# A change to a kernel

A Trainium2 kernel in raw Bass. Each change is traced through the code before it is run; then its result is given, and at the end why.

## The inputs

From the reference program:

~~~python
D_MODEL = 1024
BATCH = 1
SEQ = 128
DEPTH = 2
DEC_BATCH = 1
DEC_SEQ = 512
PAST_LEN = 128
GRID_W = 64
POS_BASE = 10000.0
N_EVEN = (DEPTH + 1) // 2
N_ODD = DEPTH // 2
N_DIR = 2
A_HEADS = 12
A_HEAD_DIM = 64
D_A = A_HEADS * A_HEAD_DIM
DECAY_LORA = 64
AAA_LORA = 64
GATE_LORA = 128
B_GROUPS = 4
B_GROUP_DIM = 64
D_B = B_GROUPS * B_GROUP_DIM
D_C = 512
CONV_WIDTH = 31
D_HEADS = 4
D_HEAD_DIM = 128
D_D = D_HEADS * D_HEAD_DIM
CHUNK = 128
N_EXPERTS = 16
D_EXPERT = 1024
EC_FACTOR = 2
RMS_EPS = 1e-6
LN_EPS = 1e-5
GN_EPS = 64e-5
kernel_name = 'hybrid_rwkv7_fnet_conformer_gmlp_ec_moe_diffusion_step'
~~~

The reference program's inputs, by name, type and shape:

~~~text
x_prompt: float32 [1, 128, 1024]
x_sample: float32 [1, 512, 1024]
state_wkv: float32 [1, 1, 2, 12, 64, 64]
c: float32 [1, 1024]
c_ctx: float32 [1024]
mod_w: float32 [2, 1024, 6144]
mod_b: float32 [2, 6144]
norm_mix: float32 [2, 1024]
norm_ffn: float32 [2, 1024]
final_norm: float32 [1024]
ev_w_in: float32 [1, 1024, 2560]
ev_w_out: float32 [1, 1024, 1024]
ev_mu_rkv: float32 [1, 3, 768]
ev_mu_wag: float32 [1, 3, 1024]
ev_w0: float32 [1, 2, 768]
ev_w1: float32 [1, 2, 1024, 64]
ev_w2: float32 [1, 2, 64, 768]
ev_a0: float32 [1, 2, 768]
ev_a1: float32 [1, 2, 1024, 64]
ev_a2: float32 [1, 2, 64, 768]
ev_g1: float32 [1, 1024, 128]
ev_g2: float32 [1, 128, 768]
ev_k_k: float32 [1, 768]
ev_k_a: float32 [1, 768]
ev_r_k: float32 [1, 12, 64]
ev_gn_w: float32 [1, 768]
ev_gn_b: float32 [1, 768]
od_w_in: float32 [1, 1024, 2048]
od_w_out: float32 [1, 1024, 1024]
od_conv_w: float32 [1, 31, 512]
od_conv_b: float32 [1, 512]
od_cln_g: float32 [1, 512]
od_cln_b: float32 [1, 512]
od_vln_g: float32 [1, 512]
od_vln_b: float32 [1, 512]
od_w_s: float32 [1, 4, 128, 128]
od_b_s: float32 [1, 4, 128]
moe_router: float32 [2, 1024, 16]
moe_router_b: float32 [2, 16]
moe_w_gate: float32 [2, 16, 1024, 1024]
moe_w_up: float32 [2, 16, 1024, 1024]
moe_w_down: float32 [2, 16, 1024, 1024]
~~~

## The kernel

This version passes the check below. Parts that the changes do not touch are left out, as marked.

~~~python
from contextlib import ExitStack, contextmanager
import numpy as np
import concourse.bass as bass
from concourse import mybir
ALU = mybir.AluOpType
ACT = mybir.ActivationFunctionType
AX = mybir.AxisListType
F32 = mybir.dt.float32
F32R = mybir.dt.float32r
U8 = mybir.dt.uint8
U32 = mybir.dt.uint32
P = 128
D = 1024
KC = D // P
# ... lines 15 to 37 left out
for _name, _w in (("ident", 128), ("headones", 128), ("rsel", 16), ("dft64", 256), ("posrow", 32), ("poscol", 256), ("tri", 1024), ("eye64", 64), ("sel", 20)):
# ... lines 39 to 49 left out
def build(nc, t):
    ctx = ExitStack()
    with ctx:
# ... lines 53 to 56 left out
        def sem(name):
            if name.startswith(("slab", "act_done", "dve_done", "pool_done", "sp_done", "pe_done", "swdma")):
                if name not in lasting:
                    lasting[name] = ctx.enter_context(nc.semaphore(name))
                return lasting[name]
            if name not in passing:
                passing[name] = scope[-1].enter_context(nc.semaphore(name))
            return passing[name]
# ... lines 65 to 84 left out
        ps = ctx.enter_context(nc.psum_tensor("ps", [P, 8, 512], F32))
# ... lines 86 to 107 left out
        def turn_sums(pe, q=3):
            pe.wait_ge(sem("xsums_copied"), 1).then_inc(sem("xsums_copied"), -1)
            for tt in range(NT):
                last = pe.matmul(token_sums(q)[:, tt:tt + 1], h[:, 4, tt * P:(tt + 1) * P], C("rsel")[:, 0:1], start=True, stop=True)
            return last
        def keep_busy(pe, bank, n):
            for _ in range(n):
                pe.matmul(ps[:, bank, 0:P], ident, ident, start=True, stop=True)
# ... lines 116 to 118 left out
        def C(name):
            lo, hi = CST[name]
            return cst[:, lo:hi] if hi <= NKEEP else work["tables"][:, lo - NKEEP:hi - NKEEP]
        class Carve:
# ... lines 123 to 125 left out
            def __call__(self, *shape, parts=P):
                n = int(np.prod(shape))
                ap = self.area[0:parts, self.at:self.at + n]
# ... lines 129 to 135 left out
        ident = C("ident")
        for name in [f"slab{n}" for n in range(8)] + ["slab_free"] + ["act_done", "dve_done", "pool_done", "sp_done", "pe_done"]:
            sem(name)
        act_done, dve_done, pool_done, sp_done = (sem(e + "_done") for e in ("act", "dve", "pool", "sp"))
# ... lines 140 to 210 left out
                    if n is not None:
                        scale_x(dve, l, n)
                        dve.wait_ge(sem("h_prompt"), KC).then_inc(sem("h_prompt"), -KC)
                    else:
                        dve.wait_ge(sem("spread"), 1).then_inc(sem("spread"), -1)
                        for c in range(KC):
                            dve.scalar_tensor_tensor(h[:, c], x[:, c], V("final", c, c + 1), pair(0), ALU.mult, ALU.mult).then_inc(sem("final_ready"), 1)
                @block.sync
                def _(sp):
                    if n is None:
                        yv = t["yT"].rearrange("(c p) n -> p c n", p=P)
                        for c in range(0, KC, 2):
                            sp.wait_ge(sem("final_ready"), 2).then_inc(sem("final_ready"), -2)
                            sp.dma_start(yv[:, c:c + 2], h[:, c:c + 2]).then_inc(sem("y_out"), 16)
                        sp.wait_ge(sem("y_out"), 64).then_inc(sem("y_out"), -64)
                        return
                    if prefetch:
                        prefetch(sp)
        PAIR0 = (NT * 2 * 2 * 4 * P + NT * 2 * 2 * 2 * HD + NT * 2 * 2 * HD, NT * 2 * 2 * 4 * P + NT * 2 * 2 * 2 * HD + NT * 2 * 2 * HD + KC * 3 * P + 2 * P)
        wqkv = t["ev_w_in"][:, 0:2304].rearrange("(c p) (s q n) -> q s p c n", p=P, s=3, q=HP)
        wlow = t["lora2"].rearrange("s p (q n) -> q p s n", q=HP)
        def first_weights():
            cv = Carve(PAIR0[0])
            return cv(KC, 3, P), cv(2, P)
        def load_pair0(sp):
            win, w2 = first_weights()
# ... lines 237 to 243 stand in the diff
            return Carve(RING * 4 * 1024 + 2 * NP)(KC, 62)
        def mod_rows():
            return work["mix"][:, 0:HP].rearrange("p c n -> p (c n)")[:, 0:D]
        def load_mods(sp, n):
            sp.wait_ge(sem("slab_free"), 1).then_inc(sem("slab_free"), -1)
            l, part, k = n // 12, n // 2 % 6, n % 2
            sp.dma_start(mod_ring()[:, n % RING], t["mod_w"][l, k * 512:(k + 1) * 512, part * D:(part + 1) * D].rearrange("(c p) n -> p c n", p=P)).then_inc(sem(f"slab{n % RING}"), 16)
        def mod_slab(pe, n):
            k, i = n % 2, n // 2 - (EARLY if n >= 2 * EARLY else 0)
            first, final = n in (0, 2 * EARLY), n in (2 * EARLY - 1, 2 * PARTS - 1)
            if n == 2 * EARLY:
                pe.wait_ge(sem("mod_read"), 1).then_inc(sem("mod_read"), -1)
            pe.wait_ge(sem(f"slab{n % RING}"), 16).then_inc(sem(f"slab{n % RING}"), -16)
            for b in range(2):
                for q in range(4):
                    last = pe.matmul(ps[32 * q:32 * q + 32, 6 + b], mod_wide()[:, 4 * k + q, 30 - 2 * i:62 - 2 * i], mod_ring()[:, n % RING, q, b * 512:(b + 1) * 512],
                                    start=first, stop=final, tile_position=(0, 32 * q))
# ... lines 261 to 284 stand in the diff
                                        bcast(V(g, 8 * l, 8 * l + 8), 2, 2), ALU.add, ALU.mult).then_inc(dve_done, 1)
            dve.wait_ge(dve_done, 1).then_inc(dve_done, -1)
        def opening():
            mix, lora = work["mix"], work["lora"]
            cv = Carve()
            ring = cv(RING, 4, 1024)
            dfp = cv(2, NP)
            wide = cv(KC, 62)
            th = cv(KC, 2)
            cv = Carve(PAIR0[1])
            w1 = cv(KC, 3, P)
            wu = cv(KC, 256)
            utok = cv(NT, 2, 2, P)
            dfs = cv(4, 2, NS)
            xm = (lora, cv(3, T))
            dh = cv(2, T)
            spare = mix[:, 0:HP].rearrange("p c n -> p (c n)")
            ufeat = spare[:, D:D + 2 * T].rearrange("p (m n) -> p m n", m=2)
            m32 = spare[:, D + 2 * T:D + 2 * T + LEVELS * 4 * HD]
            dft64 = C("dft64")
            halves = ((0, NS), (NS, T))
            SUMS = 2
            with stage() as block:
                @block.sync
                def _(sp):
                    sp.sem_inc(sem("slab_free"), RING)
                    sp.dma_start(vec[:, :], t["vec"]).then_inc(sem("vec_in"), 16)
                    sp.dma_start(cst[:, :], t["cst"][:, 0:NKEEP]).then_inc(sem("const_in"), 16)
                    sp.dma_start(work["tables"][:, :], t["cst"][:, NKEEP:]).then_inc(sem("const_in"), 16)
                    sp.dma_start(x[:, :, :], t["xT"].rearrange("(c p) n -> p c n", p=P)).then_inc(sem("x_in"), 16)
                    for n in range(HERE):
                        load_mods(sp, n)
                        if n == 3:
                            sp.dma_start(wu, t["ev_w_in"][:, 3 * 768:].rearrange("(c p) n -> p c n", p=P)).then_inc(sem("wu_in"), 16)
                        if n == 5:
                            sp.dma_start(dfs, t["dft_s"].rearrange("p (c k n) -> p c k n", c=4, k=2)).then_inc(sem("dft_in"), 16)
                            sp.dma_start(dfp, t["dft_p"].rearrange("p (k n) -> p k n", k=2)).then_inc(sem("dft_in"), 16)
                        if n == 7:
                            sp.dma_start(w1, t["lora1"].rearrange("(c p) (s n) -> p c s n", p=P, s=3)).then_inc(sem("w1_in"), 16)
                        if n == 9:
                            sp.dma_start(m32, t["m8"]).then_inc(sem("m8_in"), 16)
                        if n == 11:
# ... lines 327 to 333 stand in the diff
                def _(pool):
                    pool.memset(mean1024[:, :], 1.0 / D).then_inc(pool_done, 1)
                    pool.memset(mean512[:, :], 1.0 / 512).then_inc(pool_done, 1)
                    pool.memset(ones[:, :], 1.0).then_inc(pool_done, 1)
                    for n, v in enumerate((RMS_EPS, LN_EPS, GN_EPS)):
                        pool.memset(eps[:, n:n + 1], v).then_inc(pool_done, 1)
                    pool.wait_ge(pool_done, 6).then_inc(pool_done, -6)
                    pool.wait_ge(sem("const_in"), 32).then_inc(sem("const_in"), -32)
                    pool.sem_inc(sem("ident_in"), 1)
                    pool.wait_ge(sem("x_in"), 16).then_inc(sem("x_in"), -16)
                    row = C("posrow").rearrange("p (c r) -> p c r", c=4)
                    col = C("poscol").rearrange("p (c w) -> p c w", c=4)
                    for c in range(KC):
                        g = x[:, c, 0:NS].rearrange("p (r w) -> p r w", w=64)
                        pos = bcast(row[:, c], 2, 64) if c < 4 else bcast(col[:, c - 4], 1, 8)
                        pool.tensor_tensor(g, g, pos, ALU.add).then_inc(pool_done, 1)
                        pool.wait_ge(pool_done, 1).then_inc(pool_done, -1)
                        pool.sem_inc(sem("x_ready"), 1)
                    pool.sem_inc(sem("x_final"), 1)
                    pool.wait_ge(sem("m8_in"), 16).then_inc(sem("m8_in"), -16)
                    pool.tensor_copy(work["m8"][:, :, :, :].rearrange("p l z n -> p (l z n)"), m32).then_inc(pool_done, 1)
                    pool.wait_ge(pool_done, 1).then_inc(pool_done, -1)
                @block.tensor
                def _(pe):
                    def channels(c):
                        pe.wait_ge(sem("h_sample"), 1).then_inc(sem("h_sample"), -1)
                        pe.wait_ge(sem("h_prompt"), 1).then_inc(sem("h_prompt"), -1)
# ... lines 361 to 388 left out
                    mod_slab(pe, 0)
                    mod_slab(pe, 1)
                    pe.wait_ge(sem("ident_in"), 1).then_inc(sem("ident_in"), -1)
                    sum_x(pe, 0, SUMS)
                    sum_x(pe, 1, SUMS)
                    turn_sums(pe, SUMS).then_inc(sem("ms_ready"), 1)
                    mod_slab(pe, 2)
                    mod_slab(pe, 3)
                    spread_rates(pe)
                    mod_turn(pe, EARLY)
                    pe.wait_ge(sem("wu_in"), 16).then_inc(sem("wu_in"), -16)
                    for c in range(KC):
                        channels(c)
                        if c % 2:
                            mod_slab(pe, 4 + c // 2)
                    pe.wait_ge(sem("u_sbuf"), 1).then_inc(sem("u_sbuf"), -1)
                    for tt in range(NT):
                        along_width(tt)
                    mod_slab(pe, 8)
                    pe.wait_ge(sem("utok_copied"), 2).then_inc(sem("utok_copied"), -2)
                    pe.wait_ge(sem("dft_in"), 32).then_inc(sem("dft_in"), -32)
                    along_tokens(0)
                    mod_slab(pe, 9)
                    mod_slab(pe, 10)
                    along_tokens(1)
                    mod_slab(pe, 11)
                    pe.wait_ge(sem("w1_in"), 16).then_inc(sem("w1_in"), -16)
# ... lines 416 to 421 stand in the diff
                        act.wait_ge(act_done, 1).then_inc(act_done, -1)
                        for name in names:
                            act.sem_inc(sem(name), 1)
                    act.wait_ge(sem("vec_in"), 16).then_inc(sem("vec_in"), -16)
                    act.activation(th, V("cond").rearrange("p (c r) -> p c r", r=2), ACT.Tanh, scale=0.5).then_inc(act_done, 1)
                    done("th")
                    for m in range(KC):
                        square_x(act, m)
                    copy_sums(act, SUMS)
                    act.wait_ge(sem("ms_ready"), 1).then_inc(sem("ms_ready"), -1)
                    root_rates(act, SUMS)
                    copy_rows(act)
                    for c in range(KC):
                        act.wait_ge(sem("scaled"), 1).then_inc(sem("scaled"), -1)
                        act.activation(h[:, c, 0:NS], h[:, c, 0:NS], ACT.Identity, scale=gain[:, 0, c, 0:1], bias=mod[:, 0, 0, c, 0:1]).then_inc(act_done, 1)
                        done("h_sample", "h_mixed")
                    act.wait_ge(sem("u_ready"), 1).then_inc(sem("u_ready"), -1)
                    for m in range(2):
                        act.activation(ufeat[:, m], pair(1 + m), ACT.Copy).then_inc(act_done, 1)
                    act.wait_ge(act_done, 2).then_inc(act_done, -2)
                    act.sem_inc(sem("u_sbuf"), 1)
                    for tt in range(NT):
                        act.wait_ge(sem("utok_ready"), 1).then_inc(sem("utok_ready"), -1)
                        act.activation(utok[:, tt].rearrange("p m k n -> p (m k n)"), ps[:, tt % 2], ACT.Copy).then_inc(sem("utok_copied"), 1)
                    for m in range(2):
                        act.wait_ge(sem("fourier_ready"), 1).then_inc(sem("fourier_ready"), -1)
# ... lines 448 to 453 left out
                def _(dve):
# ... lines 455 to 486 left out
                    take_mods(dve, 0, EARLY)
# ... lines 488 to 512 left out
        def even_heads():
# ... lines 514 to 549 left out
            headones = C("headones")
            eye64 = C("eye64")
            tri = C("tri").rearrange("p (z n) -> p z n", z=2)
# ... lines 553 to 558 left out
            CORNERS = ((0, 2, 0), (2, NT, 1))
            NZ = LEVELS * NT
            s0f = s0.rearrange("p z t n -> p (z t) n")
            usf = us.rearrange("p z t n -> p (z t) n")
            halves = ((0, NS), (NS, T))
            Q, K, VV = 0, 1, 2
            QUERY_ENDS = (0, 3, NT)
            def cells_of(ap, j):
                return ap[:, j:NT + ST - j:NT + ST - 1 - 2 * j]
            steps = [[(0, j), (1, ST - 1 - j)] + ([(0, ST), (1, ST)] if j == 0 else []) for j in range(ST)]
            with stage() as block:
                @block.sync
                def _(sp):
                    wv, w2v = wqkv, wlow
                    stv = t["state"].rearrange("z q p v -> q p z v")
                    outv = t["st_out"].rearrange("z q p v -> q p z v")
                    def load_vectors(i):
                        sp.dma_start(hpv, t["hpv"][bass.ds(i, 1)].rearrange("a p n -> p (a n)")).then_inc(sem("hpv_in"), 16)
                    def load_weights(i):
                        for s in (K, Q, VV):
                            sp.dma_start(win[:, :, s], wv[bass.ds(i, 1), s].rearrange("a p c n -> p (a c) n")).then_inc(sem("win_in"), 16)
                        sp.dma_start(w2, w2v[bass.ds(i, 1), :, 0:2].rearrange("a p s n -> p (a s) n")).then_inc(sem("win_in"), 16)
                    def load_gate(i):
                        sp.dma_start(wg, w2v[bass.ds(i, 1), :, 2].rearrange("a p n -> p (a n)")).then_inc(sem("wg_in"), 16)
                    def load_state(i):
                        sp.dma_start(stin, stv[bass.ds(i, 1)].rearrange("a p z v -> p (a z) v")).then_inc(sem("state_in"), 16)
# ... lines 585 to 591 stand in the diff
                    with sp.Fori(0, HP - 1) as i:
                        sp.wait_ge(sem("hpv_free"), 1).then_inc(sem("hpv_free"), -1)
                        load_vectors(i + 1)
                        sp.wait_ge(sem("win_free"), 1).then_inc(sem("win_free"), -1)
                        load_weights(i + 1)
                        sp.wait_ge(sem("state_free"), 1).then_inc(sem("state_free"), -1)
                        load_state(i + 1)
                        sp.wait_ge(sem("sout_ready"), 1).then_inc(sem("sout_ready"), -1)
                        sp.dma_start(outv[bass.ds(i, 1)].rearrange("a p z v -> p (a z) v"), sout).then_inc(sem("state_out"), 16)
                        sp.wait_ge(sem("state_out"), 16).then_inc(sem("state_out"), -16)
                        sp.sem_inc(sem("sout_free"), 1)
                        sp.wait_ge(sem("wg_free"), 1).then_inc(sem("wg_free"), -1)
                        load_gate(i + 1)
                    sp.wait_ge(sem("hpv_free"), 1).then_inc(sem("hpv_free"), -1)
                    sp.wait_ge(sem("win_free"), 1).then_inc(sem("win_free"), -1)
                    load_out(sp, 0, t["ev_w_out"])
                    sp.wait_ge(sem("state_free"), 1).then_inc(sem("state_free"), -1)
                    sp.wait_ge(sem("sout_ready"), 1).then_inc(sem("sout_ready"), -1)
                    sp.dma_start(outv[HP - 1], sout).then_inc(sem("state_out"), 16)
                    sp.wait_ge(sem("mat_free"), 1).then_inc(sem("mat_free"), -1)
                    for q in range(1, 4):
                        load_out(sp, q, t["ev_w_out"])
                    sp.wait_ge(sem("wg_free"), 1).then_inc(sem("wg_free"), -1)
                    sp.wait_ge(sem("state_out"), 16).then_inc(sem("state_out"), -16)
                @block.tensor
                def _(pe):
                    HALF = ((0, HD), (HD, P))
                    def slot_read(n=1):
# ... lines 620 to 668 left out
                    def old_state(j, bank):
                        pe.wait_ge(sem("s0_ready"), 1).then_inc(sem("s0_ready"), -1)
                        for q, (z, tt) in enumerate(steps[j]):
                            pe.matmul(ps[:, bank, q * P:(q + 1) * P], ar[:, z, tt, 0], s0[:, z, tt], start=True, stop=False)
                            for hh in range(2):
                                lo, hi = hh * HD, hh * HD + HD
                                last = pe.matmul(ps[:, bank, q * P + lo:q * P + hi], mat[:, tt, z, hh, 2], vtok[:, tt, lo:hi], start=False, stop=hh == 1)
                        last.then_inc(sem("r_ready"), 1)
                    def heads(following):
                        n = 0
                        for tt in range(NT):
                            if tt in QUERY_ENDS[:-1]:
                                pe.wait_ge(sem("feat_ready"), 1).then_inc(sem("feat_ready"), -1)
                            for z in range(2):
                                if n == 2:
                                    pe.wait_ge(sem("ymean_read"), 1).then_inc(sem("ymean_read"), -1)
# ... lines 685 to 759 left out
                        def corner(g):
                            upto("yw_copied", NZ - NT + g + 1)
                            first, end, bank = CORNERS[g >= CORNERS[1][0]]
                            for hh in range(2):
                                for z, (lo, hi) in enumerate(HALF):
                                    at = (g - first) * P + hh * HD
                                    last = pe.matmul(ps[lo:hi, bank, at:at + HD], yw[lo:hi, g, 0, hh], invT(g, z, hh, lo, hi), start=True, stop=True)
                            if g == end - 1:
                                last.then_inc(sem("corner_ready"), 1)
                        for q in range(NZ + 2):
# ... lines 770 to 775 left out
                            if q == NZ:
                                if following:
# ... lines 778 to 784 left out
                            if following and q == 2:
                                take_weights()
                            if following and q % 3 == 2 and q < 3 * KC:
# ... lines 788 to 791 left out
                        if following:
# ... lines 793 to 797 left out
                        for j, cells in enumerate(steps):
                            if j:
                                old_state(j, 6)
                                if following:
# ... lines 802 to 808 left out
                            if following:
                                ahead(3 * j + 1)
                            if not following:
# ... lines 812 to 821 left out
                            if not following:
                                keep_busy(pe, 5, 5)
                            if following:
                                ahead(3 * j + 2)
                        for tt in range(NT):
                            for z in range(2):
                                last = pe.matmul(pair(3)[:, tt * P:(tt + 1) * P], s0[:, z, tt], ar[:, z, tt, 1], start=z == 0, stop=False)
                            if following and tt + 1 in QUERY_ENDS[1:]:
# ... lines 830 to 833 left out
                                    pe.matmul(pair(3)[lo:hi, tt * P:(tt + 1) * P], us[:, z, tt, lo:hi], mat[:, tt, z, hh, 1], start=False, stop=False)
                                for hh in range(2):
                                    lo, hi = hh * HD, hh * HD + HD
                                    last = pe.matmul(pair(3)[lo:hi, tt * P:(tt + 1) * P], vtok[:, tt, lo:hi], mat[:, tt, z, hh, 3], start=False, stop=z == 1)
                        last.then_inc(sem("y_ready"), 1)
                        if following:
                            slot_read()
                        pe.wait_ge(sem("wg_in"), 16).then_inc(sem("wg_in"), -16)
                        for a, b in halves:
                            last = pe.matmul(pair(0)[:, a:b], wg, lora[:, 2, a:b], start=True, stop=True)
                        last.then_inc(sem("gate_ready"), 1)
                        pe.wait_ge(sem("y_sbuf"), 1).then_inc(sem("y_sbuf"), -1)
                        for a, b in halves:
                            last = pe.matmul(pair(2)[:, a:b], headones, ysb[:, a:b], start=True, stop=True)
                        last.then_inc(sem("ymean_ready"), 1)
                        if not following:
                            y_variance()
                            pe.wait_ge(sem("slab0"), 16).then_inc(sem("slab0"), -16)
                            for c in EARLY_OUT:
                                out_chunk(pe, 0, c, c == 0, False)
                            pe.wait_ge(sem("ymean_read"), 1).then_inc(sem("ymean_read"), -1)
                            for c in EARLY_OUT:
                                out_chunk(pe, 1, c, c == 0, False)
                    def slabs(a, b):
                        for n in range(a, b):
                            mod_slab(pe, n)
# ... lines 860 to 886 stand in the diff
                    heads(False)
                @block.scalar
                def _(act):
                    def done(*names):
                        act.wait_ge(act_done, 1).then_inc(act_done, -1)
                        for name in names:
                            act.sem_inc(sem(name), 1)
                    def copy_raw(s, q, *names):
                        act.wait_ge(sem("e_ready"), 1).then_inc(sem("e_ready"), -1)
                        if s == VV:
                            act.wait_ge(sem("r_shifted"), 1).then_inc(sem("r_shifted"), -1)
                        act.activation(raw[:, place[s]], pair(q), ACT.Copy).then_inc(act_done, 1)
                        done("raw_ready", "e_read", *names)
                    def decay_tanh(z, lw=lw, q=None):
                        if z == 0:
                            act.wait_ge(sem("hv_act"), 1).then_inc(sem("hv_act"), -1)
                        act.wait_ge(sem("e_ready"), 1).then_inc(sem("e_ready"), -1)
                        act.activation(lw[z], pair(1 - z if q is None else q), ACT.Tanh, scale=0.5, bias=hv[:, 12 + z:13 + z]).then_inc(act_done, 1)
                        done("e_read", "lw_ready")
                    def icl_tanh(z, q, *names):
                        act.wait_ge(sem("e_ready"), 1).then_inc(sem("e_ready"), -1)
                        if z == 0:
                            act.wait_ge(sem("k_shifted"), 1).then_inc(sem("k_shifted"), -1)
                        act.activation(icl[z], pair(q), ACT.Tanh, scale=0.5, bias=hv[:, 14 + z:15 + z]).then_inc(act_done, 1)
                        done("e_read", "icl_ready", *names)
                    def rel_done():
# ... lines 913 to 926 left out
                    def copy_r(j, bank):
                        act.wait_ge(sem("r_ready"), 1).then_inc(sem("r_ready"), -1)
                        n = len(steps[j])
                        act.activation(rs[:, 0:n], ps[:, bank, 0:n * P].rearrange("p (u n) -> p u n", u=n), ACT.Copy).then_inc(act_done, 1)
# ... lines 931 to 943 left out
                    def heads(following):
# ... lines 945 to 955 left out
                        for u in range(NZ):
# ... lines 957 to 959 left out
                            if u == 3 * KC:
                                act.wait_ge(sem("tail_done"), 1).then_inc(sem("tail_done"), -1)
                                if following:
                                    copy_raw(K, 0)
                        for first, end, bank in CORNERS:
                            n = end - first
                            act.wait_ge(sem("corner_ready"), 1).then_inc(sem("corner_ready"), -1)
                            act.activation(mat[0:HD, first:end, 0, :, 0, HD:P], ps[0:HD, bank, 0:n * P].rearrange("p (t h n) -> p t h n", t=n, h=2), ACT.Copy).then_inc(act_done, 1)
                            act.activation(mat[HD:P, first:end, 1, :, 0, 0:HD], ps[HD:P, bank, 0:n * P].rearrange("p (t h n) -> p t h n", t=n, h=2), ACT.Copy).then_inc(act_done, 1)
                            act.wait_ge(act_done, 1).then_inc(act_done, -1)
                            done("corner_copied")
                        if following:
                            decay_tanh(0, q=2)
                        for j, cells in enumerate(steps):
                            if j:
                                copy_r(j, 6)
                            if following and j == 1:
# ... lines 977 to 986 left out
                            if following:
# ... lines 988 to 997 left out
                        if following:
# ... lines 999 to 1001 left out
                        done("y_sbuf", *(() if following else ("mat_free",)))
                        if following:
# ... lines 1004 to 1010 left out
                        if not following:
# ... lines 1012 to 1021 left out
                    copy_raw(Q, 1)
                    icl_tanh(0, 1)
                    copy_raw(VV, 0)
                    icl_tanh(1, 1, "win_free")
                    copy_rows(act)
                    act.wait_ge(sem("ahead_done"), 1).then_inc(sem("ahead_done"), -1)
                    act.sem_inc(sem("gate_read"), 1)
                    act.sem_inc(sem("gate_copied"), 1)
                    copy_bonus()
                    act.activation(ysq, rkv[:, VV], ACT.Square).then_inc(act_done, 1)
                    done("ysq_ready")
                    for i in range(HP - 1):
                        heads(True)
                    heads(False)
                @block.gpsimd
                def _(pool):
                    pool.memset(s0, 0.0).then_inc(pool_done, 1)
                    pool.memset(gnv, 0.0).then_inc(pool_done, 1)
                    pool.wait_ge(pool_done, 2).then_inc(pool_done, -2)
                    pool.sem_inc(sem("s0_zero"), 1)
                    with pool.Fori(0, HP) as i:
                        for s in (K, Q, VV):
                            src, out = raw[:, place[s]], shf[:, place[s]]
                            pool.wait_ge(sem("raw_ready"), 1).then_inc(sem("raw_ready"), -1)
                            pool.tensor_tensor(out[:, 1:T - 1], src[:, 0:T - 2], src[:, 2:T], ALU.add).then_inc(pool_done, 1)
                            pool.wait_ge(pool_done, 1).then_inc(pool_done, -1)
                            pool.tensor_copy(out[:, 0:NS + 1:NS], src[:, 1:NS + 2:NS]).then_inc(pool_done, 1)
                            pool.tensor_copy(out[:, NS - 1:T:NP], src[:, NS - 2:T - 1:NP]).then_inc(pool_done, 1)
                            pool.wait_ge(pool_done, 2).then_inc(pool_done, -2)
                            pool.sem_inc(sem("shf_ready"), 1)
                        pool.wait_ge(sem("invT_free"), 1).then_inc(sem("invT_free"), -1)
                        pool.tensor_copy(xx.rearrange("p g z k h n -> p (g z k h) n"), bcast(eye64, 1, NT * 8)).then_inc(pool_done, 1)
                        pool.wait_ge(pool_done, 1).then_inc(pool_done, -1)
                        pool.sem_inc(sem("invT_reset"), 1)
                @block.vector
                def _(dve):
                    def done(n=1):
                        dve.wait_ge(dve_done, n).then_inc(dve_done, -n)
                    def col(name, k=0):
                        n = HPV[name] + k
                        return hv[:, n:n + 1]
                    def vectors():
                        dve.wait_ge(sem("hpv_in"), 16).then_inc(sem("hpv_in"), -16)
                        dve.tensor_copy(hv[:, 0:NHPV], hpv).then_inc(dve_done, 1)
                        dve.tensor_scalar(hv[:, 12:16], hpv[:, 3:7], 0.5, None, ALU.mult).then_inc(dve_done, 1)
                        dve.tensor_scalar(hv[:, 16:17], hpv[:, 8:9], -1.0, 1.0, ALU.mult, ALU.add).then_inc(dve_done, 1)
                        done(3)
                        dve.sem_inc(sem("hv_act"), 1)
                        dve.sem_inc(sem("hpv_free"), 1)
                    def decay(z, lw=lw):
                        dve.wait_ge(sem("lw_ready"), 1).then_inc(sem("lw_ready"), -1)
                        dve.tensor_scalar(lw[z], lw[z], -EXPH / 2, -EXPH / 2, ALU.mult, ALU.add).then_inc(dve_done, 1)
                        done()
                        for tt in range(NT):
                            dve.tensor_tensor_scan(rel[:, z, tt, 1:P + 1], ones[:, :], lw[z][:, tt * P:(tt + 1) * P], 0.0, ALU.mult, ALU.add).then_inc(dve_done, 1)
                        done(NT)
                        dve.tensor_scalar(ctr, rel[:, z, :, P], 0.5, None, ALU.mult).then_inc(dve_done, 1)
                        done()
                        dve.tensor_tensor(rel[:, z, :, 1:P + 1], rel[:, z, :, 1:P + 1], bcast(ctr, 2, P), ALU.subtract).then_inc(dve_done, 1)
                        dve.tensor_scalar(rel[:, z, :, 0], ctr, -1.0, None, ALU.mult).then_inc(dve_done, 1)
                        done(2)
# ... lines 1083 to 1116 left out
                        dve.tensor_tensor(kn, kn, rkv[:, K], ALU.mult).then_inc(dve_done, 1)
                        done()
                        dve.wait_ge(sem("exp_ready"), 1).then_inc(sem("exp_ready"), -1)
                        dve.tensor_tensor(kp[:, z], tiles(kn), fb[z], ALU.mult).then_inc(dve_done, 1)
                        dve.tensor_copy(ec[:, z], eN[:, z, :, 0]).then_inc(dve_done, 1)
                        done(2)
                    def norm_features(z):
                        b = icl[z]
                        dve.scalar_tensor_tensor(b, b, -1.0, kk, ALU.mult, ALU.mult).then_inc(dve_done, 1)
                        done()
                        dve.tensor_tensor(nb[:, z], tiles(b), fb[z], ALU.mult).then_inc(dve_done, 1)
                        done()
                    def features(z):
                        key_features(z)
                        norm_features(z)
                    def bonus_input():
                        dve.scalar_tensor_tensor(shf[:, 0], rkv[:, Q], col("r_k"), rkv[:, K], ALU.mult, ALU.mult).then_inc(dve_done, 1)
                        done()
                        dve.sem_inc(sem("bonus_in"), 1)
                        dve.sem_inc(sem("ahead_done"), 1)
                    def queries(following):
                        for a, b in zip(QUERY_ENDS, QUERY_ENDS[1:]):
                            if following:
                                dve.wait_ge(sem("ar_read"), 1).then_inc(sem("ar_read"), -1)
                            for z in range(2):
                                dve.tensor_tensor(ar[:, z, a:b, 0], tiles(kk)[:, a:b], fa[z][:, a:b], ALU.mult).then_inc(dve_done, 1)
                                dve.tensor_tensor(ar[:, z, a:b, 1], tiles(rkv[:, Q])[:, a:b], fr[z][:, a:b], ALU.mult).then_inc(dve_done, 1)
                            done(4)
                            dve.sem_inc(sem("feat_ready"), 1)
                        dve.sem_inc(sem("invT_free"), 1)
                    def y_centred():
                        dve.wait_ge(sem("ymean_ready"), 1).then_inc(sem("ymean_ready"), -1)
                        dve.scalar_tensor_tensor(yc, pair(2), -1.0 / HD, ysb, ALU.mult, ALU.add).then_inc(dve_done, 1)
                        done()
                        dve.sem_inc(sem("yc_ready"), 1)
                    def y_rate(k):
                        if k == 0:
                            dve.wait_ge(sem("yroot_ready"), 1).then_inc(sem("yroot_ready"), -1)
                        dve.reciprocal(root[:, k * 160:(k + 1) * 160], root[:, k * 160:(k + 1) * 160]).then_inc(dve_done, 1)
                        done()
                    def y_scaled():
                        dve.tensor_tensor(yc, yc, root, ALU.mult).then_inc(dve_done, 1)
                        done()
                    def y_shifted():
                        dve.tensor_scalar(yc, yc, gnv[:, 0:1], gnv[:, 1:2], ALU.mult, ALU.add).then_inc(dve_done, 1)
                        done()
                        dve.tensor_tensor(yc, yc, bon, ALU.add).then_inc(dve_done, 1)
                        done()
                    def y_gated(slot):
                        dve.wait_ge(sem("gate_copied"), 1).then_inc(sem("gate_copied"), -1)
                        dve.tensor_tensor(mix[:, slot].rearrange("p a n -> p (a n)"), yc, gate, ALU.mult).then_inc(dve_done, 1)
                        done()
                    def bonus():
                        dve.wait_ge(sem("bonus_copied"), 1).then_inc(sem("bonus_copied"), -1)
                        dve.tensor_tensor(bon, shf[:, 0], rkv[:, VV], ALU.mult).then_inc(dve_done, 1)
                        dve.tensor_copy(gnv, hv[:, HPV["gn_w"]:HPV["gn_w"] + 2]).then_inc(dve_done, 1)
                        done(2)
                    def tail(n, i):
                        if n < 4:
# ... lines 1176 to 1196 left out
                    def heads(i, following):
# ... lines 1198 to 1240 left out
                        if following:
# ... lines 1242 to 1245 left out
                        if following:
# ... lines 1247 to 1249 left out
                        if following:
                            key_features(1)
                            normed_k()
                            shift(Q)
                        advance(2)
                        if following:
                            norm_features(0)
                            norm_features(1)
                            shift(VV)
                            bonus_input()
                            queries(True)
                        y_centred()
                        dve.sem_inc(sem("ymean_read"), 1)
                        if not following:
                            for k in range(4):
                                y_rate(k)
                            y_scaled()
                            y_shifted()
                            y_gated(slice(0, 1))
                    dve.wait_ge(sem("s0_zero"), 1).then_inc(sem("s0_zero"), -1)
                    vectors()
                    shift(K)
                    decay(0)
                    decay(1, (lw0, bon))
                    normed_k()
                    shift(Q)
                    features(0)
# ... lines 1277 to 1287 stand in the diff
        def out_proj(l):
            with stage() as block:
                @block.sync
                def _(sp):
                    sp.dma_start(x[:, :, :], t["xsave"].rearrange("(c p) n -> p c n", p=P)).then_inc(sem("x_back"), 16)
                @block.tensor
                def _(pe):
                    for m in range(KC):
                        if m < 2:
                            last = out_chunk(pe, m, HP - 1, False, True)
                        else:
                            if m % 2 == 0:
                                pe.wait_ge(sem(f"slab{m // 2}"), 16).then_inc(sem(f"slab{m // 2}"), -16)
                            if m >= 4:
                                pe.wait_ge(sem("out_read"), 2 if m == 4 else 1).then_inc(sem("out_read"), -2 if m == 4 else -1)
                            for c in range(KC):
                                last = out_chunk(pe, m, c, c == 0, c == KC - 1)
                        last.then_inc(sem("out_ready"), 1)
                        if m == KC - 2:
                            sum_x(pe, 0)
                    pe.wait_ge(sem("out_read"), 3).then_inc(sem("out_read"), -3)
                    keep_busy(pe, 0, 6)
                    sum_x(pe, 1)
                    turn_sums(pe)
                @block.scalar
                def _(act):
# ... lines 1314 to 1326 left out
        def norm_route(l, prefetch):
# ... lines 1328 to 1334 left out
            left = cv(NS, parts=48)
            vi = cv(2, CAPS, parts=48)
# ... lines 1337 to 1339 left out
            with stage() as block:
# ... lines 1341 to 1363 left out
                def _(pe):
# ... lines 1365 to 1378 left out
                    for tt in range(NT):
                        last = pe.matmul(ps[:, 4, tt * E:(tt + 1) * E], part[:, tt * P:(tt + 1) * P], C("rsel"), start=True, stop=True)
# ... lines 1381 to 1702 left out
        def odd_mixer():
# ... lines 1704 to 1718 left out
            bs = cv(4, P, parts=1)
# ... lines 1720 to 2061 left out
def _constants():
# ... lines 2063 to 2085 left out
    put("sel", np.tile(np.eye(32)[:, 0:20], (4, 1)))
# ... lines 2087 to 2142 left out
~~~

## The check

Each version is built for the chip and then run in the instruction-level simulator with its race detector on. The run must end, and the outputs must be finite and agree with the reference within bounds. A version can fail by a data race, a semaphore race, a deadlock, NaN or inf, wrong values, a read of memory that it has not written, or a refusal by the build. The simulator fills memory that was never written with NaN and refuses most reads of bytes that still belong to an earlier tile.

## Change 1, to the kernel above

~~~diff
--- before.py
+++ after.py
@@ -237,7 +237,7 @@
             for s in range(3):
                 sp.dma_start(win[:, :, s], wqkv[0, s]).then_inc(sem("slab4"), 16)
             sp.dma_start(w2, wlow[0, :, 0:2]).then_inc(sem("slab4"), 16)
-        RING, PARTS, EARLY, HERE = 3, 12, 2, 12
+        RING, PARTS, EARLY, HERE, BESIDE = 3, 12, 2, 12, 6
         def mod_ring():
             return Carve()(RING, 4, 1024)
         def mod_wide():
@@ -261,24 +261,25 @@
             last.then_inc(sem("slab_free"), 1)
             if final:
                 pe.drain().then_inc(sem("rows_ready"), 1)
-        def mod_turn(pe, parts):
+        def mod_turn(pe, parts, bank=6):
             w = 2 * parts
             pe.wait_ge(sem("rows_copied"), 1).then_inc(sem("rows_copied"), -1)
             for j in range(KC):
-                last = pe.matmul(ps[:, 6, w * j:w * j + w], mod_rows()[:, j * P:(j + 1) * P], C("sel")[:, 0:w], start=True, stop=True)
+                last = pe.matmul(ps[:, bank, w * j:w * j + w], mod_rows()[:, j * P:(j + 1) * P], C("sel")[:, 0:w], start=True, stop=True)
             last.then_inc(sem("mod_done"), 1)
         def copy_rows(act):
             act.wait_ge(sem("rows_ready"), 1).then_inc(sem("rows_ready"), -1)
             act.activation(mod_rows(), psf[:, 6 * 512:8 * 512], ACT.Copy).then_inc(sem("rows_copied"), 1)
-        def take_mods(dve, a, b):
+        def take_mods(dve, a, b, bank=6):
             dve.wait_ge(sem("mod_done"), 1).then_inc(sem("mod_done"), -1)
             out = mod[:, :, :, :, :].rearrange("p l s j r -> p (l s) j r")[:, a:b]
             bias = V("mod_b").rearrange("p (s j) -> p s j", j=KC)[:, a:b]
-            got = ps[:, 6, 0:2 * KC * (b - a)].rearrange("p (j s r) -> p s j r", j=KC, r=2)
+            got = ps[:, bank, 0:2 * KC * (b - a)].rearrange("p (j s r) -> p s j r", j=KC, r=2)
             for i in range(b - a):
                 dve.tensor_tensor(out[:, i], got[:, i], bcast(bias[:, i], 2, 2), ALU.add).then_inc(dve_done, 1)
             dve.wait_ge(dve_done, b - a).then_inc(dve_done, a - b)
-            dve.sem_inc(sem("mod_read"), 1)
+            if b < PARTS:
+                dve.sem_inc(sem("mod_read"), 1)
         def take_gain(dve, l, n):
             part, g = ((1, "norm_mix"), (4, "norm_ffn"))[n]
             dve.scalar_tensor_tensor(gain[:, 2 * l + n], mod[:, l, part], 1.0,
@@ -327,7 +328,7 @@
                             sp.wait_ge(sem("x_final"), 1).then_inc(sem("x_final"), -1)
                             sp.dma_start(t["xsave"].rearrange("(c p) n -> p c n", p=P), x[:, :, :]).then_inc(sem("x_saved"), 16)
                     load_pair0(sp)
-                    for n in range(HERE, HERE + RING):
+                    for n in range(HERE, HERE + BESIDE + RING):
                         load_mods(sp, n)
                     sp.wait_ge(sem("x_saved"), 16).then_inc(sem("x_saved"), -16)
                 @block.gpsimd
@@ -416,6 +417,8 @@
                     pe.wait_ge(sem("fourier_read"), 2).then_inc(sem("fourier_read"), -2)
                     for c in range(KC):
                         low_rank(c)
+                        if c >= KC - BESIDE:
+                            mod_slab(pe, HERE + c - (KC - BESIDE))
                 @block.scalar
                 def _(act):
                     def done(*names):
@@ -585,7 +588,7 @@
                     load_vectors(0)
                     load_state(0)
                     load_gate(0)
-                    for n in range(HERE + RING, 2 * PARTS):
+                    for n in range(HERE + BESIDE + RING, 2 * PARTS):
                         load_mods(sp, n)
                     sp.wait_ge(sem("slab_free"), RING).then_inc(sem("slab_free"), -RING)
                     sp.sem_inc(sem("sout_free"), 1)
@@ -860,27 +863,26 @@
                     pe.wait_ge(sem("slab4"), 64).then_inc(sem("slab4"), -64)
                     project(K, 0, range(KC))
                     low_rank(0, 0, 1)
-                    slabs(12, 13)
+                    slabs(18, 19)
                     slot_read()
                     low_rank(0, 1, 0)
                     slot_read()
                     project(Q, 1, (0, 1))
-                    slabs(13, 14)
+                    slabs(19, 20)
                     slot_read()
                     knorm(0)
                     project(Q, 1, range(2, KC))
-                    slabs(14, 16)
+                    slabs(20, 21)
                     slot_read()
                     project(VV, 0, (0, 1))
                     slot_read()
                     low_rank(1, 0, 1)
-                    slabs(16, 17)
+                    slabs(21, 22)
                     project(VV, 0, range(2, KC))
                     slot_read()
                     low_rank(1, 1, 1)
-                    slabs(17, 2 * PARTS)
-                    mod_turn(pe, PARTS - EARLY)
-                    pe.wait_ge(sem("mod_read"), 1).then_inc(sem("mod_read"), -1)
+                    slabs(22, 2 * PARTS)
+                    mod_turn(pe, PARTS - EARLY, 5)
                     slot_read(2)
                     for i in range(HP - 1):
                         heads(True)
@@ -1277,11 +1279,11 @@
                     shift(VV)
                     features(1)
                     bonus_input()
-                    take_mods(dve, EARLY, PARTS)
+                    queries(False)
+                    take_mods(dve, EARLY, PARTS, 5)
+                    dve.sem_inc(sem("ymean_read"), 1)
                     for l, n in ((0, 1), (1, 0), (1, 1)):
                         take_gain(dve, l, n)
-                    queries(False)
-                    dve.sem_inc(sem("ymean_read"), 1)
                     for i in range(HP - 1):
                         heads(i, True)
                     heads(HP - 1, False)
~~~

### Trace

1. The hunks in order.
 - Constants: `BESIDE = 6` is added beside `RING, PARTS, EARLY, HERE = 3, 12, 2, 12`.
 - `mod_turn` and `take_mods` take a PSUM bank, default 6; `mod_read` is incremented only if `b < PARTS`.
 - The opening's sync queue loads slabs 12..20 instead of 12..14.
 - The opening's tensor queue runs `mod_slab` 12..17 after `low_rank(c)`, c = 2..7.
 - The heads' sync queue loads 21..23 instead of 15..23.
 - The heads' tensor prologue runs slabs 18..23, calls `mod_turn(pe, PARTS - EARLY, 5)` and loses its `mod_read` wait.
 - The heads' vector prologue runs `queries(False)` before `take_mods(dve, EARLY, PARTS, 5)`, then increments `ymean_read`, then takes the gains.

2. Slab tokens. `sp.sem_inc(sem("slab_free"), RING)` gives 3. Load n takes one and slab n returns one, so load n needs slab n-3. Load 12 needs slab 9, load 15 needs slab 12 (after `low_rank(2)`), and load 20 needs slab 17 (after `low_rank(7)`). All of these slabs are in the opening. In the heads, load 21 needs slab 18 and load 23 needs slab 20. Slabs 21..23 leave 3 for `sp.wait_ge(sem("slab_free"), RING)`. Tokens: 3 + 24 - 24 = 3. Does the sync queue block on something the tensor queue waits for? `load_pair0` and the w1, wu and dft loads are issued before load 12, so no cycle appears.

3. Slab coverage and flags. Opening: 12 + c - 2 for c = 2..7 gives 12..17. Heads: 18, 19, 20, 21, then 22 and 23. Each runs once. `first` is true only for 0 and 4, `final` only for 3 and 23. Could `low_rank` clear the bits of banks 6 and 7 between slabs? The before version already carried the group from slab 11 through all eight `low_rank` calls to slab 12, so banks 6 and 7 held a live partial sum across them. Interleaving does not alter that.

4. `mod_read`. The opening's `take_mods(dve, 0, EARLY)` has b = 2 < 12 and increments; slab 4 waits and decrements. The second call has b = 12 and does not increment, and its wait is deleted. One against one.

5. Bank 5. The prologue's projections name slots 0 and 1. The slot reads show `knorm(0)` fitting slot 0 between decay z = 1 and `project(VV, 0, ...)`. `pair(3)` covers banks 6 and 7, so `pair(2)` covers 4 and 5. `mod_turn` writes 8 * 20 = 160 columns, inside one bank. The next write to that pair in `heads` should be behind `if n == 2: pe.wait_ge(sem("ymean_read"), 1)`, and `ymean_read` now follows `take_mods`. The bank used at each n is on lines left out. Banks 6 and 7 are read by `copy_rows`, and `mod_turn` waits on `rows_copied` before any head matmul, so removing the `mod_read` wait is covered there.

6. Deadlock on the new vector order. `queries(False)` waits for nothing outside its own `done`. `take_mods` waits on `mod_done`, which needs `rows_copied`, which needs `rows_ready` after slab 23; the scalar queue reaches `copy_rows` after `icl_tanh(1, ...)`. None waits on `ymean_read`. No cycle.

7. What did the old order of `take_mods` before `queries` protect? `queries` ends with `dve.sem_inc(sem("invT_free"), 1)`. The pool queue answers: `pool.wait_ge(sem("invT_free"), 1)` and then `pool.tensor_copy(xx.rearrange("p g z k h n -> p (g z k h) n"), bcast(eye64, 1, NT * 8))`. Formerly the increment came after `mod_done`, so after slab 23. Now it does not wait for `mod_done`.

8. Where is `xx`? `PAIR0[0]` is the sum of three terms: `NT*2*2*4*P`, `NT*2*2*2*HD` and `NT*2*2*HD`. They match `mat[:, tt, z, hh, k]` with four blocks of P, `xx` with its g, z, k, h of NT*8 rows by 64, and `yw[.., g, 0, hh]`. With NT = 5, P = 128 and HD = 64: mat 0..10240, xx 10240..12800, yw 12800..14080. The carve lines themselves are left out; the order of the terms and the shapes support this placement. In the same default area `mod_ring` is `Carve()(RING, 4, 1024)`, 0..12288, and `mod_wide` starts at 12288 + 2*NP = 12544 and runs 496 to 13040. So `xx` covers the upper half of ring slot 2 (8192..12288) and columns 12544..12800 of `mod_wide`. Even if the three regions were ordered differently, they fill 0..14080 together, and the ring and `mod_wide` cover most of it.

9. Is the pool copy held back otherwise? Pool first waits for three `raw_ready`, the last from `copy_raw(VV, 0)`. The vector queue, before `queries`, passes `features(1)`, which needs icl z = 1, hence `icl_tanh(1, 1, ...)`, hence the matmuls of `low_rank(1, 1, 1)`. On the tensor queue `slabs(22, 2 * PARTS)` comes after that call. Slab 23 reads `mod_ring()[:, 2, q, ...]`, q = 0..3, where q = 2 and 3 lie at 10240..12288; slabs 22 and 23 both read `mod_wide`. Before `heads`, their completion reaches others only by `slab_free`, `rows_ready` and `mod_done`. Pool waits for none of these, and the vector queue waits for `mod_done` only after `invT_free`.

10. Does the sync queue add to it? Load 23 writes ring slot 2 and completes on `slab2`, which the tensor queue alone consumes before slab 23. The pool copy is unordered against that DMA write too. The Trainium skill says engines run in parallel and synchronize only through semaphores, and that unsynchronized access to the same memory is a hazard. No path closes this one.

11. Forecast. Tokens, flags, `mod_read` and bank 5 close as far as the printed lines go. The open item is the pool write of `xx` over the ring and `mod_wide` while slabs 22 and 23 have no ordering with it, because `invT_free` is now signalled ahead of `mod_done`. With the race detector on, this would be reported as a data race in SBUF before any wrong modulation value reached an output. The remaining doubt is the unseen carve of `xx`.

Verdict before the run: it fails with a data race (chance of passing: 14 in 100).

### Result

The version failed with a data race.

~~~text
RaceCondition: Single-core race (core 0)
WRITE(wk_0) without proper synchronization with prior op READ(wk_0) which is PE instruction #389, but this WRITE is only synchronized with PE instructions through #378.
Prior Instruction I-991 :  PE Matmult out=[dt.float32@ps_set+265216:[[4096, 32], [1, 512]]] in=[dt.float32@wk_0_set+10240:[[32416, 128], [1, 512]], dt.float32@wk_0_set+12928:[[32416, 128], [1, 32]]] start_tensor_calc=False stop_tensor_calc=True tile_size=(128, 32) tile_position=(0, 64) 
Current Instruction I-8501 :  PL TensorCopy out=[dt.float32@wk_0_set+10240:[[32416, 128], [1, 2560]]] in=[dt.float32@tables_0_set+1568:[[1652, 128], [0, 40], [1, 64]]]  update:S[pool_done]++1
~~~

## Trying a fix

Step 9 found it. The `wk_0` write at 10240 of 2560 columns is Pool's `xx` copy I-8501; I-991, PE #389, is slab 23 (q = 2, b = 0), reading ring slot 2 at 10240 and `mod_wide` at 12928. The repair must hold `invT_free` behind `mod_done`.

~~~diff
--- before.py
+++ after.py
@@ -1146,5 +1146,6 @@
                             done(4)
                             dve.sem_inc(sem("feat_ready"), 1)
-                        dve.sem_inc(sem("invT_free"), 1)
+                        if following:
+                            dve.sem_inc(sem("invT_free"), 1)
                     def y_centred():
                         dve.wait_ge(sem("ymean_ready"), 1).then_inc(sem("ymean_ready"), -1)
@@ -1282,4 +1283,5 @@
                     queries(False)
                     take_mods(dve, EARLY, PARTS, 5)
+                    dve.sem_inc(sem("invT_free"), 1)
                     dve.sem_inc(sem("ymean_read"), 1)
                     for l, n in ((0, 1), (1, 0), (1, 1)):
~~~

The first `invT_free` now follows the wait for `mod_done`, so Pool's copy follows slab 23 and load 23, as before the change. The count stays one plus HP - 1, for HP pool turns. No printed wait before `mod_turn` needs `invT_reset`, so no cycle appears. The remaining risk is the unseen carve of `ar`, which `queries(False)` still writes early, and the banks used for n below 2. These look likely to hold. Chance of passing: 82 in 100.

The patched version passed the check.

The run confirms that the race is gone and the counts hold; the patched version was not run on a chip. It cures the fault: Pool's copy again follows slab 23, and `queries(False)` stays early. "The repair must hold `invT_free` behind `mod_done`" is too strict: only the `xx` copy has to follow slab 23, so a tensor-queue signal for Pool would also do. The patch gives up overlap of that copy with `take_mods`.

## Why change 1 failed

The rule comes from the code: `xx` shares storage with the slab ring and `mod_wide`, so the Pool copy that resets it must follow slab 23's matmuls. Before the change, `take_mods` waited for `mod_done` ahead of `queries(False)`, and that protected these lines.

The fault could show on a chip too (not run): the Trainium skill's overview says engines run in parallel, ordered only by semaphores, and calls unsynchronized access a real hazard. Eye values could replace slab weights.

The trace in hindsight. The forecast of the change was right. Step 7 decided it, with steps 8 and 9 giving the overlap and the missing path.

Recounted: 10240 + 2560 + 1280 = 14080, `mod_wide` 12544..13040, tokens 3 + 24 - 24 = 3.

The message settles step 8's doubt about where `xx` lies: the copy starts at 10240 and runs 2560. Step 5 rested on left-out lines for `pair` and the bank at each n, and step 9 partly on left-out lines for what `features(1)` waits on. The pass of the patched version supports step 5, in the simulator only.

Step 10's second hazard, load 23's DMA write to slot 2, is closed in the patched version by the same path: the tensor queue waits for `slab2` before slab 23, and `mod_done` follows that slab.

To carry over. When a signal such as `invT_free` is moved ahead of a wait, list every engine that answers it and check whether the dropped wait also ordered earlier accesses, DMA writes included, to storage that the answerer uses, perhaps under another name, where either side writes or, in PSUM, where two engines touch one bank and quadrant.
